# A change to a kernel

A Trainium2 kernel in Tile for eight cores. Each change is traced through the code before it is run; then its result is given, and at the end why.

## The inputs

From the reference program:

~~~python
D_MODEL = 1024
BATCH = 1
SEQ = 256
DEPTH = 1
N_Q_HEADS = 8
N_KV_HEADS = 4
GQA_GROUP = N_Q_HEADS // N_KV_HEADS
HEAD_DIM = 128
WINDOW = 128
BLOCK = 128
N_HALO = -(-WINDOW // BLOCK)
NEG_INF = -1e30
CONV_CH = D_MODEL
CONV_WIDTH = 31
CONV_PAD = (CONV_WIDTH - 1) // 2
CONV_IN_W = 2 * CONV_CH
Q_W = N_Q_HEADS * HEAD_DIM
KV_W = N_KV_HEADS * HEAD_DIM
GATE_W = 2 * D_MODEL
Q_OFF = CONV_IN_W
K_OFF = Q_OFF + Q_W
V_OFF = K_OFF + KV_W
G_OFF = V_OFF + KV_W
IN_WIDTH = G_OFF + GATE_W
N_GROUPS = 4
EXPERTS_PER_GROUP = 8
N_EXPERTS = N_GROUPS * EXPERTS_PER_GROUP
TOP_K = 2
EXPERT_HIDDEN = D_MODEL // 4
LN_EPS = 1e-5
DEEPNORM_ALPHA = (2.0 * DEPTH) ** 0.25
DEEPNORM_BETA = (8.0 * DEPTH) ** -0.25
kernel_name = "hybrid_conv_swa_hmoe_encoder"
_drawn_inputs = setup_float32
def setup_float32(seed: int = 0) -> dict:
    key = jax.random.key(0)
    ks = jax.random.split(key, 24)
    L, D = DEPTH, D_MODEL
    f32 = jnp.float32
    def nrm(k, shape, scale):
        return jax.random.normal(k, shape, f32) * scale
    x = nrm(ks[0], (BATCH, SEQ, D), 1.0)
    w_in = nrm(ks[1], (L, D, IN_WIDTH), D ** -0.5)
    w_in = w_in.at[:, :, V_OFF:V_OFF + KV_W].multiply(DEEPNORM_BETA)
    return {
        "x": x,
        "w_in": w_in,
        "b_gate": nrm(ks[2], (L, GATE_W), 0.02),
        "w_dw": nrm(ks[3], (L, CONV_WIDTH, CONV_CH), CONV_WIDTH ** -0.5),
        "b_dw": nrm(ks[4], (L, CONV_CH), 0.02),
        "conv_ln_g": 1.0 + nrm(ks[5], (L, CONV_CH), 0.02),
        "conv_ln_b": nrm(ks[6], (L, CONV_CH), 0.02),
        "w_conv_proj": nrm(ks[7], (L, CONV_CH, D), CONV_CH ** -0.5),
        "attn_sink": nrm(ks[8], (L, N_Q_HEADS), 0.5),
        "w_attn_proj": nrm(ks[9], (L, Q_W, D), Q_W ** -0.5),
        "w_out": nrm(ks[10], (L, D, D), D ** -0.5 * DEEPNORM_BETA),
        "ln1_g": 1.0 + nrm(ks[11], (L, D), 0.02),
        "ln1_b": nrm(ks[12], (L, D), 0.02),
        "w_router_group": nrm(ks[13], (L, D, N_GROUPS), D ** -0.5),
        "b_router_group": nrm(ks[14], (L, N_GROUPS), 0.01),
        "w_router_expert": nrm(ks[15], (L, D, N_EXPERTS), D ** -0.5),
        "b_router_expert": nrm(ks[16], (L, N_EXPERTS), 0.01),
        "w_gate_up": nrm(ks[17], (L, N_EXPERTS, D, 2 * EXPERT_HIDDEN), D ** -0.5),
        "w_down": nrm(ks[18], (L, N_EXPERTS, EXPERT_HIDDEN, D), EXPERT_HIDDEN ** -0.5 * DEEPNORM_BETA),
        "ln2_g": 1.0 + nrm(ks[19], (L, D), 0.02),
        "ln2_b": nrm(ks[20], (L, D), 0.02),
    }
def setup_float32(seed=0):
    import zlib
    import numpy as np
    out = dict(_drawn_inputs(seed))
    spreads = {}
    factors = {'b_gate': 8.0,
     'b_dw': 7.782,
     'conv_ln_g': 8.0,
     'conv_ln_b': 8.0,
     'attn_sink': 42.046,
     'b_router_group': 5.963,
     'b_router_expert': 17.347,
     'ln2_g': 8.122,
     'ln2_b': 8.38}
    for name, (base, spread) in spreads.items():
        noise = np.random.default_rng([zlib.crc32(name.encode()), seed]).standard_normal(out[name].shape)
        drawn = base * np.exp(spread * noise) if base else spread * noise
        out[name] = __import__('jax').numpy.asarray(drawn.astype(out[name].dtype))
    for name, factor in factors.items():
        out[name] = (out[name] * factor).astype(out[name].dtype)
    return out
def setup_inputs():
    return {k: jnp.asarray(v).astype(jnp.bfloat16) for k, v in setup_float32(0).items()}
~~~

## The kernel

This version passes the check below. Parts that the changes do not touch are left out, as marked.

~~~python
import numpy as np
import concourse.bass as bass
from concourse import mybir
BF = mybir.dt.bfloat16
HF = mybir.dt.float16
F32 = mybir.dt.float32
I32 = mybir.dt.int32
ACT = mybir.ActivationFunctionType
ALU = mybir.AluOpType
AX = mybir.AxisListType
ET = mybir.EngineType
ALL8 = ("core_a", "core_b", "hbm")
ALPHA = 2.0 ** 0.25
EPS = 1e-5
GROUPS = [list(range(8))]
CAP = 64
def input_shard_spec():
    return {
        "w_dw": (None, None, ALL8),
        "b_dw": (None, ALL8),
        "w_conv_proj": (None, None, ALL8),
        "w_attn_proj": (None, None, ALL8),
        "w_out": (None, ALL8, None),
        "attn_sink": (None, ALL8),
    }
def kernel(tc, ins, outs):
# ... lines 27 to 31 left out
    def after(inst, dep):
        tc.add_manual_dep(
            inst.ins, dep.ins.name,
            mybir.DependencyInfo(mybir.DependencyClass.Sync, mybir.DependencyReason.DATA),
            reason="keep the DMA queues free for the exchange",
        )
    with (
        tc.tile_pool(name="sb", bufs=1) as sb,
        tc.tile_pool(name="wk", bufs=3) as wk,
        tc.tile_pool(name="ov", bufs=1) as ov,
        tc.tile_pool(name="ps", bufs=4, space=bass.MemoryType.PSUM) as ps,
        tc.tile_pool(name="psb", bufs=1, space=bass.MemoryType.PSUM) as psb,
    ):
        def S(shape, dt, name):
            return sb.tile(shape, dt, name=name)
        def G(shape, dt, name):
            return ps.tile(shape, dt, name=name, tag="g")
        def B4(i, shape, dt, name):
            return psb.tile(shape, dt, name=name, tag=f"b{i}")
        h_rx = S([128, 2, 128], HF, "h_rx")
# ... lines 52 to 55 left out
        x1t = [S([128, 8, 128], HF, f"x1t{b}") for b in range(2)]
        mk = S([128, 2, 4], BF, "mk")
        cw = S([128, 2, 4], F32, "cw")
# ... lines 59 to 64 left out
        ):
            (sem_h, sem_st, sem_s, sem_o, sem_y0, sem_y1, sem_x, sem_k, sem_c, sem_m0, sem_m1, sem_f0, sem_f1) = cc.sems
            def bcast(dst, src, sem, **kw):
                n = cc.remote_dma_broadcast_einops(dst, src, remote_sem=sem, **kw)
                return n, cc.last_trigger
# ... lines 70 to 72 left out
            V = S([16, 256], BF, "V")
# ... lines 74 to 79 left out
            nc.scalar.dma_start(out=V[0:15, 64:192], in_=ins["w_dw"][0, 1:31:2, :])
            def wslice(off, name, parts=1, dep=None):
                t = S([128, 8, 128], BF, name)
                w = 8 // parts
                for i in range(parts):
                    d = nc.sync.dma_start(out=t[:, i * w:(i + 1) * w, :], in_=w_in[:, i * w:(i + 1) * w, bass.ds(off, 128)])
                    if dep is not None and i == 0:
                        after(d, dep)
                return t
# ... lines 89 to 122 left out
            HP = S([128, 2, 288], HF, "HP")
# ... lines 124 to 127 left out
            id2 = S([128, 64], BF, "id2")
            nc.vector.tensor_add(id2[:], ident[:, 0:64], ident[:, 64:128])
            warm = G([128, 512], F32, "warm")
            for i in range(5):
                nc.tensor.matmul(warm[:], lhsT=onesf[:, 0:128], rhs=onesf[:], start=True, stop=True)
            xT = S([128, 8, 256], BF, "xT")
            tps = []
# ... lines 135 to 149 left out
            DG = [S([128, 16, 64], BF, f"DG{h}") for h in range(2)]
            def diag(eng, h, a, b):
                eng.tensor_tensor(
                    out=DG[h][:, a:b, :], in0=id2[:].unsqueeze(1).to_broadcast([128, b - a, 64]),
                    in1=vT[:, h, a:b].unsqueeze(2).to_broadcast([128, b - a, 64]), op=ALU.mult)
            diag(nc.vector, 0, 0, 16)
            diag(nc.gpsimd, 1, 8, 16)
            diag(nc.vector, 1, 0, 8)
            def proj(w, name):
                p = G([128, 256], F32, name)
                for k in range(8):
                    nc.tensor.matmul(p[:], lhsT=w[:, k, :], rhs=xT[:, k, :], start=(k == 0), stop=(k == 7))
                return p
# ... lines 163 to 168 left out
            for h in range(2):
                r = slice(64 * h, 64 * h + 64)
                nc.vector.scalar_tensor_tensor(out=HP[r, h, 15:271], in0=th[r, :], scalar=1.0, in1=ap_[r, :], op0=ALU.add, op1=ALU.mult)
                q = slice(64 - 64 * h, 128 - 64 * h)
                if h == 0:
                    nc.scalar.copy(HP[q, h, 14:270], HP[r, h, 15:271])
                else:
                    nc.vector.tensor_copy(HP[q, h, 14:270], HP[r, h, 15:271])
            cp = [B4(b, [128, 2, 64], F32, f"cp{b}") for b in range(2)]
            for h in range(2):
                for b in range(2):
# ... lines 180 to 197 left out
            st_tx = S([128, 4], F32, "st_tx")
            jk = S([128, 128], F32, "jk")
            for b in range(2):
                h_done = nc.vector.scalar_tensor_tensor(
                    out=h_tx[:, b, :], in0=cp[b][:].rearrange("p h c -> p (h c)"), scalar=1.0, in1=bdw[:],
                    op0=ALU.mult, op1=ALU.add, accum_out=st_tx[:, b:b + 1])
                if b == 0:
                    h_near = h_done
                nc.scalar.activation(jk[:], h_tx[:, b, :], ACT.Square, accum_out=st_tx[:, 2 + b:3 + b])
            n, h_sent = bcast(h_rx[:].rearrange("p b c -> p (b c)"), h_tx[:].rearrange("p b c -> p (b c)"), sem_h, rearrange="R (S q) f -> S (R q) f")
            cc.wait_inc(sem_h, n, acquire=[h_rx[:]])
            n, _ = bcast(st_rx[:], st_tx[:], sem_st, rearrange="R (S q) f -> S (R q) f")
            cc.wait_inc(sem_st, n, acquire=[st_rx[:]])
            def whole(n, name, pat, dep=None):
                t = S([128, 8, 128], BF, name)
                d = nc.sync.dma_start(out=t[:], in_=ins[n][0].rearrange(pat, k=8))
                if dep is not None:
                    after(d, dep)
                return t
# ... lines 217 to 221 left out
            qp = proj(w_q, "qp")
            qT = S([128, 256], HF, "qT")
            nc.scalar.copy(qT[:], qp[:])
            kp = proj(w_k, "kp")
            kT = S([128, 256], HF, "kT")
            nc.vector.tensor_copy(kT[:], kp[:])
            def ln_stats(sums, squares, nm_):
                sp_ = G([128, 4], F32, nm_ + "sp")
                nc.tensor.matmul(sp_[:, 0:2], lhsT=Qm[:], rhs=sums, start=True, stop=True)
                nc.tensor.matmul(sp_[:, 2:4], lhsT=Qm[:], rhs=squares, start=True, stop=True)
                mu = S([128, 2], F32, nm_ + "mu")
                nc.vector.tensor_copy(mu[:], sp_[:, 0:2])
                va = S([128, 2], F32, nm_ + "va")
                nc.vector.scalar_tensor_tensor(out=va[:], in0=mu[:, 0:2], scalar=-1.0, in1=mu[:, 0:2], op0=ALU.mult, op1=ALU.mult)
                vb = S([128, 2], F32, nm_ + "vb")
                nc.vector.scalar_tensor_tensor(out=vb[:], in0=va[:], scalar=EPS, in1=sp_[:, 2:4], op0=ALU.add, op1=ALU.add)
                rs = S([128, 2], F32, nm_ + "rs")
                nc.gpsimd.tensor_tensor(out=rs[:], in0=vb[:], in1=mhalf[:], op=ALU.pow)
                return mu, rs
            def ln_center(z, mu, gi, nm_):
                zc = S([128, 2, 128], F32, nm_ + "zc")
                for b in range(2):
                    nc.vector.scalar_tensor_tensor(out=zc[:, b, :], in0=z[:, b, :], scalar=mu[:, b:b + 1], in1=gb[:, gi, :], op0=ALU.subtract, op1=ALU.mult)
                return zc
            def ln_out(zc, rs, gi, out_ap, b):
                return nc.vector.scalar_tensor_tensor(out=out_ap, in0=zc[:, b, :], scalar=rs[:, b:b + 1], in1=gb[:, gi + 1, :], op0=ALU.mult, op1=ALU.add)
            for i in range(2):
                gbp = B4(2 + i, [128, 3, 128], F32, f"gbp{i}")
                nc.tensor.matmul(gbp[:].rearrange("p i c -> p (i c)"), lhsT=sj[:], rhs=gbc[:, 3 * i:3 * i + 3, :].rearrange("p i c -> p (i c)"), start=True, stop=True)
                nc.scalar.copy(gb[:, 3 * i:3 * i + 3, :], gbp[:])
            mu, rs = ln_stats(st_rx[:, 0:2], st_rx[:, 2:4], "cl")
            zc = ln_center(h_rx, mu, 0, "cl")
            sp = G([128, 2, 256], F32, "sp")
            for b in range(2):
                nc.tensor.matmul(sp[:, b, :], lhsT=qT[:, b * 128:(b + 1) * 128], rhs=kT[:], start=True, stop=True)
            vp = G([128, 2, 128], F32, "vp")
            for b in range(2):
                for k in range(8):
                    nc.tensor.matmul(vp[:, b, :], lhsT=xT[:, k, b * 128:(b + 1) * 128], rhs=w_v[:, k, :], start=(k == 0), stop=(k == 7))
            v_sb = S([128, 2, 128], HF, "v_sb")
            nc.scalar.copy(v_sb[:], vp[:])
            sc = S([128, 2, 256], F32, "sc")
            mx = S([128, 2], F32, "mx")
            nm = S([128, 2], F32, "nm")
            pe = S([128, 2, 256], HF, "pe")
            den = S([128, 2], F32, "den")
            es = S([128, 2], F32, "es")
            dg = S([128, 2, 128], HF, "dg")
            def scores(b):
                nc.vector.tensor_tensor_reduce(out=sc[:, b, :], in0=sp[:, b, :], in1=bias[:, b, :], scale=128.0 ** -0.5, scalar=sink[:, 0:1], op0=ALU.add, op1=ALU.max, accum_out=mx[:, b:b + 1])
                nc.vector.tensor_scalar(out=nm[:, b:b + 1], in0=mx[:, b:b + 1], scalar1=-1.0, scalar2=None, op0=ALU.mult)
# ... lines 273 to 286 left out
            stp = G([128, 2, 128], HF, "stp")
            s_tx = S([128, 8, 16, 2], HF, "s_tx")
            for b in range(2):
                s_near = nc.vector.scalar_tensor_tensor(out=s2[:, b, :], in0=ht[:, b, :], scalar=1.0, in1=hn[:, b, :], op0=ALU.add, op1=ALU.mult)
                nc.tensor.transpose(stp[:, b, :], s2[:, b, :], identh[:])
                nc.scalar.activation(pe[:, b, :], sc[:, b, :], ACT.Exp, bias=nm[:, b:b + 1], accum_out=den[:, b:b + 1])
            nc.vector.tensor_scalar(
                out=s_tx[:].rearrange("c j q b -> c b j q"), in0=stp[:].rearrange("c b (j q) -> c b j q", q=16),
                scalar1=0.5, scalar2=None, op0=ALU.mult)
            n, s_sent = bcast(s_all[:], s_tx[:].rearrange("c j q b -> c j (q b)"), sem_s, repeat="R p k t -> S p R k t")
            cc.wait_inc(sem_s, n, acquire=[s_all[:]])
# ... lines 298 to 334 left out
            E = S([128, 8 * 144], BF, "E")
# ... lines 336 to 346 left out
            for e in range(4):
# ... lines 348 to 351 left out
                for i in range(2):
                    pieces.append((wdn[e][:, i:i + 1, :], src, e, slice(i, i + 1)))
            def load_experts(k, dep=None):
                for i in range(k):
                    if not pieces:
                        return
                    dst, src, e, sl = pieces.pop(0)
                    d = nc.sync.dma_start(out=dst, in_=src[bass.ds(pid + 8 * e, 1)][0, :, sl, :])
                    if i == 0 and dep is not None:
                        after(d, dep)
            load_experts(1)
            def keep_warm(k, lhsT, rhs):
                w = G([128, 512], F32, "kw")
                for i in range(k):
                    nc.tensor.matmul(w[:, 0:rhs.shape[-1]], lhsT=lhsT, rhs=rhs, start=True, stop=True)
            keep_warm(3, o_tx[:, 0:128], wo[:, 0:512])
            cop = G([128, 8, 32], F32, "cop")
            for k in range(8):
                nc.tensor.matmul(cop[:], lhsT=wcp[:, k, :], rhs=s_all[:, :, k, :], start=(k == 0), stop=(k == 7))
            mix = [S([128, 256], HF, f"mix{i}") for i in range(2)]
            nc.vector.scalar_tensor_tensor(out=mix[0][:], in0=tg[0][:], scalar=1.0, in1=cop[:].rearrange("p a b -> p (a b)"), op0=ALU.add, op1=ALU.mult)
            yp = [B4(i, [128, 512], F32, f"yp{i}") for i in range(4)]
            def w_out(i):
                mv = mix[i][:].rearrange("c (p b) -> c b p", b=2)
                for hf in range(2):
                    for b in range(2):
                        nc.tensor.matmul(yp[2 * hf + b][:], lhsT=mv[:, b, :], rhs=wo[:, hf * 512:hf * 512 + 512], start=(i == 0), stop=(i == 1))
            w_out(0)
            aop = G([128, 256], F32, "aop")
            for k in range(8):
                nc.tensor.matmul(aop[:], lhsT=wap[:, k, :], rhs=o_all[:, k, :], start=(k == 0), stop=(k == 7))
            nc.vector.scalar_tensor_tensor(out=mix[1][:], in0=tg[1][:], scalar=1.0, in1=aop[:], op0=ALU.add, op1=ALU.mult)
            w_out(1)
            def exchange(bk, tx, rx, sems, scale):
                for hf in range(2):
                    s0 = scale if isinstance(scale, float) else scale[:, 0:1]
                    s1 = scale if isinstance(scale, float) else scale[:, 1:2]
                    nc.scalar.activation(tx[hf][:, 0, :], bk[2 * hf][:], ACT.Copy, scale=s0)
                    e = nc.vector.tensor_scalar(out=tx[hf][:, 1, :], in0=bk[2 * hf + 1][:], scalar1=s1, scalar2=None, op0=ALU.mult)
                    if hf == 0:
                        near = e
                    n, t = bcast(rx[hf][:].rearrange("p b j c -> p (b j c)"), tx[hf][:].rearrange("p b c -> p (b c)"), sems[hf], rearrange="R (S q) f -> S (R q) f")
                    cc.wait_inc(sems[hf], n, acquire=[rx[hf][:]])
                return near
            y_tx = [S([128, 2, 512], HF, f"y_tx{i}") for i in range(2)]
            y_sent = exchange(yp, y_tx, y_rx, [sem_y0, sem_y1], 0.5)
            load_experts(5, y_sent)
            def fold(rx, res, nm_):
                fp = G([128, 2, 128], F32, nm_)
                nc.tensor.matmul(fp[:], lhsT=identh[:], rhs=res[:], start=True, stop=False)
                for j in range(8):
                    nc.tensor.matmul(fp[:], lhsT=E[:, j * 128:(j + 1) * 128], rhs=rx[j // 4][:, :, j % 4, :], start=False, stop=(j == 7))
                sm = S([128, 2], F32, nm_ + "sm")
                nc.vector.tensor_reduce(out=sm[:], in_=fp[:], axis=AX.X, op=ALU.add)
                sq = S([128, 2], F32, nm_ + "sq")
                for b in range(2):
                    nc.scalar.activation(jk[:], fp[:, b, :], ACT.Square, accum_out=sq[:, b:b + 1])
                return fp, sm, sq
            keep_warm(8, mix[1][:, 0:128], wo[:, 0:512])
            fp, sm, sq = fold(y_rx, xoa, "f1")
            mu, rs = ln_stats(sm[:], sq[:], "l1")
            keep_warm(4, mix[1][:, 0:128], wo[:, 0:512])
            zc = ln_center(fp, mu, 2, "l1")
            x1h = S([128, 2, 128], HF, "x1h")
            n = 0
            for b in range(2):
# ... lines 418 to 421 left out
                n += k
            cc.wait_inc(sem_x, n, acquire=[x1t[0][:], x1t[1][:]])
            load_experts(1, x_near)
            x1T = S([128, 8, 2, 16], HF, "x1T")
# ... lines 426 to 447 left out
            n, k_sent = bcast(mk[:], k_tx[:].rearrange("p e g -> p (e g)"), sem_k, rearrange="R (b q) (S g) -> S (R q) b g", sizes={"b": 2, "q": 16})
            cc.wait_inc(sem_k, n, acquire=[mk[:]])
            load_experts(99, k_near)
            keep_warm(8, x1h[:, 1, :], wo[:, 0:512])
            nmx = S([32, 2], F32, "nmx")
            nc.vector.tensor_scalar(out=nmx[:, 0:1], in0=top[:, 0:1], scalar1=-1.0, scalar2=None, op0=ALU.mult)
            nc.vector.tensor_scalar(out=nmx[:, 1:2], in0=gmax[:], scalar1=-1.0, scalar2=None, op0=ALU.mult)
            ex = S([32, 32], F32, "ex")
            nc.scalar.activation(ex[:], emf, ACT.Exp, bias=nmx[:, 0:1])
            gex = S([32, 4], F32, "gex")
            ss = S([32, 2], F32, "ss")
            nc.scalar.activation(gex[:], lp[:, 0:4], ACT.Exp, bias=nmx[:, 1:2], accum_out=ss[:, 1:2])
            exm = S([32, 32], F32, "exm")
            nc.vector.scalar_tensor_tensor(out=exm[:], in0=emf, scalar=top[:, 1:2], in1=ex[:], op0=ALU.is_ge, op1=ALU.mult, accum_out=ss[:, 0:1])
            pp = G([128, 2, 4], F32, "pp")
            nc.tensor.matmul(pp[:], lhsT=tri[:], rhs=mk[:], start=True, stop=False, skip_group_check=True)
            nc.tensor.matmul(pp[:, 1, :], lhsT=onesf[:, 0:128], rhs=mk[:, 0, :], start=False, stop=True, skip_group_check=True)
            cnt = G([128, 4], F32, "cnt")
# ... lines 466 to 471 left out
            P = [S([128, 2, 2, CAP], BF, f"P{t}") for t in range(2)]
# ... lines 473 to 475 left out
            rr = S([32, 1], F32, "rr")
            nc.vector.tensor_mul(rr[:], ss[:, 0:1], ss[:, 1:2])
            nc.vector.reciprocal(rr[:], rr[:])
            c_tx = S([32, 8, 4], F32, "c_tx")
            nc.vector.tensor_scalar(out=c_tx[:].rearrange("p e g -> p g e"), in0=exm[:].rearrange("p (g e) -> p g e", e=8), scalar1=rr[:, 0:1], scalar2=0.5, op0=ALU.mult, op1=ALU.mult)
            n, c_sent = bcast(cw[:], c_tx[:].rearrange("p e g -> p (e g)"), sem_c, rearrange="R (b q) (S g) -> S (R q) b g", sizes={"b": 2, "q": 16})
            cc.wait_inc(sem_c, n, acquire=[cw[:]])
            xa1 = S([128, 2, 128], HF, "xa1")
            nc.scalar.activation(xa1[:], x1h[:], ACT.Copy, scale=ALPHA)
            ci = S([128, 5], I32, "ci")
            wtok = S([128, 2], F32, "wtok")
            xg = [S([128, 8, 2 * CAP], HF, f"xg{t}") for t in range(2)]
            for t in range(2):
                for hf in range(2):
# ... lines 490 to 493 left out
                    if hf == 0:
                        nc.vector.tensor_copy(xg[t][:, 0:4, :], gps[:])
                    else:
                        nc.scalar.copy(xg[t][:, 4:8, :], gps[:])
                if t == 0:
                    nc.vector.tensor_copy(ci[:, 0:4], cnt[:])
                    nc.vector.tensor_reduce(out=ci[:, 4:5], in_=ci[:, 0:4], axis=AX.X, op=ALU.max)
                    nc.vector.tensor_reduce(out=wtok[:], in_=cw[:], axis=AX.X, op=ALU.add)
            def swiglu(g, u, n, tag, wk=wk):
                t = wk.tile([128, 2, n], F32, name="mt", tag="mt" + tag)
                nc.scalar.activation(t[:], g, ACT.Tanh, scale=0.5)
                a1 = wk.tile([128, 2, n], F32, name="ma", tag="ma" + tag)
                nc.vector.scalar_tensor_tensor(out=a1[:], in0=t[:], scalar=1.0, in1=g, op0=ALU.add, op1=ALU.mult)
                act = wk.tile([128, 2, n], HF, name="act", tag="act" + tag)
                nc.vector.tensor_mul(act[:], a1[:], u)
                return act
            def gate_up(e, xs, tag=""):
                gu = G([128, 4, CAP], F32, f"gu{e}" + tag)
                for j in range(4):
                    for k in range(8):
                        nc.tensor.matmul(gu[:, j, :], lhsT=wgu[e][:, k, j * 128:(j + 1) * 128], rhs=xs[:, k, :], start=(k == 0), stop=(k == 7))
                return swiglu(gu[:, 0:2, :], gu[:, 2:4, :], CAP, tag)
            mp = [B4(i, [128, 512], F32, f"mp{i}") for i in range(4)]
            PT = [S([128, 2, 128], BF, f"PT{t}") for t in range(2)]
            def down_pair(t, acts):
                ys = [S([128, 512], HF, f"ys{t}{hf}") for hf in range(2)]
                for hf in range(2):
                    ysl = G([128, 512], F32, f"ysl{t}{hf}")
                    for hb in range(2):
                        for i in range(2):
                            nc.tensor.matmul(ysl[CAP * i:CAP * i + CAP, :], lhsT=acts[i][:, hb, :], rhs=wdn[2 * t + i][:, hb, hf * 512:hf * 512 + 512],
                                             start=(hb == 0), stop=(hb == 1), skip_group_check=True)
                    if hf == 0:
                        nc.vector.tensor_copy(ys[hf][:], ysl[:])
                    else:
                        nc.scalar.copy(ys[hf][:], ysl[:])
                return ys
            def scatter(pt, ys, start, stop):
                for hf in range(2):
                    for b in range(2):
                        nc.tensor.matmul(mp[2 * hf + b][:], lhsT=pt[:, b, :], rhs=ys[hf][:], start=start, stop=stop, skip_group_check=True)
# ... lines 535 to 540 left out
            acts.append(gate_up(1, xg[0][:, :, CAP:2 * CAP]))
            acts.append(gate_up(2, xg[1][:, :, 0:CAP]))
            ys0 = down_pair(0, acts[0:2])
            scatter(PT[0], ys0, True, False)
            REST = 256 - CAP
            def overflow(e):
                pw = ov.tile([128, 2], F32, name="pw", tag="pw")
                nc.vector.tensor_scalar(out=pw[:], in0=pos[:, :, bass.ds(e, 1)].rearrange("p b o -> p (b o)"), scalar1=-float(CAP), scalar2=None, op0=ALU.add)
                Pw = ov.tile([128, 2, REST], BF, name="Pw", tag="Pw")
                nc.vector.tensor_tensor(out=Pw[:], in0=pw[:].unsqueeze(2).to_broadcast([128, 2, REST]), in1=slot[:, 0:REST].unsqueeze(1).to_broadcast([128, 2, REST]), op=ALU.is_equal)
                xw = ov.tile([128, 8, REST], HF, name="xw", tag="xw")
                for kk in range(4):
                    gw = G([128, 2, REST], F32, "gw")
                    for k in range(2):
                        for b in range(2):
                            nc.tensor.matmul(gw[:, k, :], lhsT=x1t[b][:, 2 * kk + k, :], rhs=Pw[:, b, :], start=(b == 0), stop=(b == 1))
                    nc.vector.tensor_copy(xw[:, 2 * kk:2 * kk + 2, :], gw[:])
                half = []
                for i in range(2):
                    gu = G([128, 2, REST], F32, f"guw{i}")
                    for j in range(2):
                        for k in range(8):
                            nc.tensor.matmul(gu[:, j, :], lhsT=wgu_all[:, bass.ds(e, 1), k, (2 * i + j) * 128:(2 * i + j + 1) * 128].rearrange("p o n -> p (o n)"), rhs=xw[:, k, :], start=(k == 0), stop=(k == 7))
                    half.append(gu)
                aw = swiglu(half[0][:], half[1][:], REST, "w", ov)
                for i, (a, w) in enumerate(((0, 128), (128, REST - 128))):
                    ptw = G([w, 2, 128], BF, f"ptw{i}")
                    for b in range(2):
                        nc.tensor.transpose(ptw[:, b, :], Pw[:, b, a:a + w], ident[:])
                    PTw = ov.tile([w, 2, 128], BF, name=f"PTw{i}", tag=f"PTw{i}")
                    nc.scalar.copy(PTw[:], ptw[:])
                    yw = [ov.tile([w, 512], HF, name=f"yw{i}{hf}", tag=f"yw{i}{hf}") for hf in range(2)]
                    for hf in range(2):
                        yl = G([w, 512], F32, f"yl{i}")
                        for hb in range(2):
                            nc.tensor.matmul(yl[:], lhsT=aw[:, hb, a:a + w], rhs=wdn_all[:, bass.ds(e, 1), hb, hf * 512:hf * 512 + 512].rearrange("p o n -> p (o n)"), start=(hb == 0), stop=(hb == 1))
                        nc.vector.tensor_copy(yw[hf][:], yl[:])
                    scatter(PTw, yw, False, False)
            n_max = nc.values_load(ci[0:1, 4:5], min_val=0, max_val=256)
            with tc.If(n_max > CAP):
                with tc.For_i(0, 4) as e:
                    n_e = nc.values_load(ci[0:1, bass.ds(e, 1)], min_val=0, max_val=256)
                    with tc.If(n_e > CAP):
                        overflow(e)
            acts.append(gate_up(3, xg[1][:, :, CAP:2 * CAP]))
            ys1 = down_pair(1, acts[2:4])
            scatter(PT[1], ys1, False, True)
            m_tx = [S([128, 2, 512], HF, f"m_tx{i}") for i in range(2)]
            exchange(mp, m_tx, m_rx, [sem_m0, sem_m1], wtok)
            keep_warm(8, PT[1][:, 0, :], ys1[0][:])
            fp, sm, sq = fold(m_rx, xa1, "f2")
            mu, rs = ln_stats(sm[:], sq[:], "l2")
            zc = ln_center(fp, mu, 4, "l2")
            x2 = S([128, 2, 128], BF, "x2")
            for b in range(2):
                ln_out(zc, rs, 4, x2[:, b, :], b)
                sem = (sem_f0, sem_f1)[b]
                n, _ = bcast(f_all[b][:], x2[:, b, :], sem, repeat="R (j q) c -> S (R q) j c", sizes={"q": 16})
# ... lines 599 to 603 left out
~~~

## The check

Each version is built for the chip and then run in the instruction-level simulator with its race detector on. The run must end, and the outputs must be finite and agree with the reference within bounds. A version can fail by a data race, a semaphore race, a deadlock, NaN or inf, wrong values, a read of memory that it has not written, or a refusal by the build. The simulator fills memory that was never written with NaN and refuses most reads of bytes that still belong to an earlier tile. Tile gives a tile its slot at its first write; tiles of one tag take their slots in the order in which the code first writes them, while other ready work may be reordered; a deadlock over slots is found when the kernel is built.

## Change 1, to the kernel above

~~~diff
--- before.py
+++ after.py
@@ -128,7 +128,7 @@
             id2 = S([128, 64], BF, "id2")
             nc.vector.tensor_add(id2[:], ident[:, 0:64], ident[:, 64:128])
             warm = G([128, 512], F32, "warm")
-            for i in range(5):
+            for i in range(4):
                 nc.tensor.matmul(warm[:], lhsT=onesf[:, 0:128], rhs=onesf[:], start=True, stop=True)
             xT = S([128, 8, 256], BF, "xT")
             tps = []
@@ -170,10 +170,7 @@
                 r = slice(64 * h, 64 * h + 64)
                 nc.vector.scalar_tensor_tensor(out=HP[r, h, 15:271], in0=th[r, :], scalar=1.0, in1=ap_[r, :], op0=ALU.add, op1=ALU.mult)
                 q = slice(64 - 64 * h, 128 - 64 * h)
-                if h == 0:
-                    nc.scalar.copy(HP[q, h, 14:270], HP[r, h, 15:271])
-                else:
-                    nc.vector.tensor_copy(HP[q, h, 14:270], HP[r, h, 15:271])
+                nc.vector.tensor_copy(HP[q, h, 14:270], HP[r, h, 15:271])
             cp = [B4(b, [128, 2, 64], F32, f"cp{b}") for b in range(2)]
             for h in range(2):
                 for b in range(2):
@@ -198,11 +195,9 @@
             st_tx = S([128, 4], F32, "st_tx")
             jk = S([128, 128], F32, "jk")
             for b in range(2):
-                h_done = nc.vector.scalar_tensor_tensor(
+                h_near = nc.vector.scalar_tensor_tensor(
                     out=h_tx[:, b, :], in0=cp[b][:].rearrange("p h c -> p (h c)"), scalar=1.0, in1=bdw[:],
                     op0=ALU.mult, op1=ALU.add, accum_out=st_tx[:, b:b + 1])
-                if b == 0:
-                    h_near = h_done
                 nc.scalar.activation(jk[:], h_tx[:, b, :], ACT.Square, accum_out=st_tx[:, 2 + b:3 + b])
             n, h_sent = bcast(h_rx[:].rearrange("p b c -> p (b c)"), h_tx[:].rearrange("p b c -> p (b c)"), sem_h, rearrange="R (S q) f -> S (R q) f")
             cc.wait_inc(sem_h, n, acquire=[h_rx[:]])
@@ -222,6 +217,11 @@
             qp = proj(w_q, "qp")
             qT = S([128, 256], HF, "qT")
             nc.scalar.copy(qT[:], qp[:])
+            def affine(i):
+                gbp = B4(2 + i, [128, 3, 128], F32, f"gbp{i}")
+                nc.tensor.matmul(gbp[:].rearrange("p i c -> p (i c)"), lhsT=sj[:], rhs=gbc[:, 3 * i:3 * i + 3, :].rearrange("p i c -> p (i c)"), start=True, stop=True)
+                nc.scalar.copy(gb[:, 3 * i:3 * i + 3, :], gbp[:])
+            affine(0)
             kp = proj(w_k, "kp")
             kT = S([128, 256], HF, "kT")
             nc.vector.tensor_copy(kT[:], kp[:])
@@ -241,16 +241,12 @@
             def ln_center(z, mu, gi, nm_):
                 zc = S([128, 2, 128], F32, nm_ + "zc")
                 for b in range(2):
-                    nc.vector.scalar_tensor_tensor(out=zc[:, b, :], in0=z[:, b, :], scalar=mu[:, b:b + 1], in1=gb[:, gi, :], op0=ALU.subtract, op1=ALU.mult)
+                    nc.vector.scalar_tensor_tensor(out=zc[:, b, :], in0=z[b], scalar=mu[:, b:b + 1], in1=gb[:, gi, :], op0=ALU.subtract, op1=ALU.mult)
                 return zc
             def ln_out(zc, rs, gi, out_ap, b):
                 return nc.vector.scalar_tensor_tensor(out=out_ap, in0=zc[:, b, :], scalar=rs[:, b:b + 1], in1=gb[:, gi + 1, :], op0=ALU.mult, op1=ALU.add)
-            for i in range(2):
-                gbp = B4(2 + i, [128, 3, 128], F32, f"gbp{i}")
-                nc.tensor.matmul(gbp[:].rearrange("p i c -> p (i c)"), lhsT=sj[:], rhs=gbc[:, 3 * i:3 * i + 3, :].rearrange("p i c -> p (i c)"), start=True, stop=True)
-                nc.scalar.copy(gb[:, 3 * i:3 * i + 3, :], gbp[:])
             mu, rs = ln_stats(st_rx[:, 0:2], st_rx[:, 2:4], "cl")
-            zc = ln_center(h_rx, mu, 0, "cl")
+            zc = ln_center([h_rx[:, b, :] for b in range(2)], mu, 0, "cl")
             sp = G([128, 2, 256], F32, "sp")
             for b in range(2):
                 nc.tensor.matmul(sp[:, b, :], lhsT=qT[:, b * 128:(b + 1) * 128], rhs=kT[:], start=True, stop=True)
@@ -260,6 +256,7 @@
                     nc.tensor.matmul(vp[:, b, :], lhsT=xT[:, k, b * 128:(b + 1) * 128], rhs=w_v[:, k, :], start=(k == 0), stop=(k == 7))
             v_sb = S([128, 2, 128], HF, "v_sb")
             nc.scalar.copy(v_sb[:], vp[:])
+            affine(1)
             sc = S([128, 2, 256], F32, "sc")
             mx = S([128, 2], F32, "mx")
             nm = S([128, 2], F32, "nm")
@@ -287,10 +284,10 @@
             stp = G([128, 2, 128], HF, "stp")
             s_tx = S([128, 8, 16, 2], HF, "s_tx")
             for b in range(2):
-                s_near = nc.vector.scalar_tensor_tensor(out=s2[:, b, :], in0=ht[:, b, :], scalar=1.0, in1=hn[:, b, :], op0=ALU.add, op1=ALU.mult)
+                nc.vector.scalar_tensor_tensor(out=s2[:, b, :], in0=ht[:, b, :], scalar=1.0, in1=hn[:, b, :], op0=ALU.add, op1=ALU.mult)
                 nc.tensor.transpose(stp[:, b, :], s2[:, b, :], identh[:])
                 nc.scalar.activation(pe[:, b, :], sc[:, b, :], ACT.Exp, bias=nm[:, b:b + 1], accum_out=den[:, b:b + 1])
-            nc.vector.tensor_scalar(
+            s_near = nc.vector.tensor_scalar(
                 out=s_tx[:].rearrange("c j q b -> c b j q"), in0=stp[:].rearrange("c b (j q) -> c b j q", q=16),
                 scalar1=0.5, scalar2=None, op0=ALU.mult)
             n, s_sent = bcast(s_all[:], s_tx[:].rearrange("c j q b -> c j (q b)"), sem_s, repeat="R p k t -> S p R k t")
@@ -359,59 +356,57 @@
                     d = nc.sync.dma_start(out=dst, in_=src[bass.ds(pid + 8 * e, 1)][0, :, sl, :])
                     if i == 0 and dep is not None:
                         after(d, dep)
-            load_experts(1)
+            load_experts(3)
             def keep_warm(k, lhsT, rhs):
                 w = G([128, 512], F32, "kw")
                 for i in range(k):
                     nc.tensor.matmul(w[:, 0:rhs.shape[-1]], lhsT=lhsT, rhs=rhs, start=True, stop=True)
-            keep_warm(3, o_tx[:, 0:128], wo[:, 0:512])
             cop = G([128, 8, 32], F32, "cop")
             for k in range(8):
                 nc.tensor.matmul(cop[:], lhsT=wcp[:, k, :], rhs=s_all[:, :, k, :], start=(k == 0), stop=(k == 7))
-            mix = [S([128, 256], HF, f"mix{i}") for i in range(2)]
+            mix = [S([128, 256], HF, f"mix{i}") for i in range(3)]
             nc.vector.scalar_tensor_tensor(out=mix[0][:], in0=tg[0][:], scalar=1.0, in1=cop[:].rearrange("p a b -> p (a b)"), op0=ALU.add, op1=ALU.mult)
-            yp = [B4(i, [128, 512], F32, f"yp{i}") for i in range(4)]
-            def w_out(i):
-                mv = mix[i][:].rearrange("c (p b) -> c b p", b=2)
-                for hf in range(2):
-                    for b in range(2):
-                        nc.tensor.matmul(yp[2 * hf + b][:], lhsT=mv[:, b, :], rhs=wo[:, hf * 512:hf * 512 + 512], start=(i == 0), stop=(i == 1))
-            w_out(0)
             aop = G([128, 256], F32, "aop")
             for k in range(8):
                 nc.tensor.matmul(aop[:], lhsT=wap[:, k, :], rhs=o_all[:, k, :], start=(k == 0), stop=(k == 7))
             nc.vector.scalar_tensor_tensor(out=mix[1][:], in0=tg[1][:], scalar=1.0, in1=aop[:], op0=ALU.add, op1=ALU.mult)
-            w_out(1)
+            nc.vector.tensor_add(mix[2][:], mix[0][:], mix[1][:])
+            yp = [B4(i, [128, 512], F32, f"yp{i}") for i in range(4)]
+            mv = mix[2][:].rearrange("c (p b) -> c b p", b=2)
+            for hf in range(2):
+                for b in range(2):
+                    nc.tensor.matmul(yp[2 * hf + b][:], lhsT=mv[:, b, :], rhs=wo[:, hf * 512:hf * 512 + 512], start=True, stop=True)
             def exchange(bk, tx, rx, sems, scale):
                 for hf in range(2):
                     s0 = scale if isinstance(scale, float) else scale[:, 0:1]
                     s1 = scale if isinstance(scale, float) else scale[:, 1:2]
-                    nc.scalar.activation(tx[hf][:, 0, :], bk[2 * hf][:], ACT.Copy, scale=s0)
-                    e = nc.vector.tensor_scalar(out=tx[hf][:, 1, :], in0=bk[2 * hf + 1][:], scalar1=s1, scalar2=None, op0=ALU.mult)
-                    if hf == 0:
-                        near = e
+                    near = nc.scalar.activation(tx[hf][:, 0, :], bk[2 * hf][:], ACT.Copy, scale=s0)
+                    nc.vector.tensor_scalar(out=tx[hf][:, 1, :], in0=bk[2 * hf + 1][:], scalar1=s1, scalar2=None, op0=ALU.mult)
                     n, t = bcast(rx[hf][:].rearrange("p b j c -> p (b j c)"), tx[hf][:].rearrange("p b c -> p (b c)"), sems[hf], rearrange="R (S q) f -> S (R q) f")
                     cc.wait_inc(sems[hf], n, acquire=[rx[hf][:]])
                 return near
             y_tx = [S([128, 2, 512], HF, f"y_tx{i}") for i in range(2)]
             y_sent = exchange(yp, y_tx, y_rx, [sem_y0, sem_y1], 0.5)
-            load_experts(5, y_sent)
+            load_experts(6, y_sent)
             def fold(rx, res, nm_):
-                fp = G([128, 2, 128], F32, nm_)
-                nc.tensor.matmul(fp[:], lhsT=identh[:], rhs=res[:], start=True, stop=False)
-                for j in range(8):
-                    nc.tensor.matmul(fp[:], lhsT=E[:, j * 128:(j + 1) * 128], rhs=rx[j // 4][:, :, j % 4, :], start=False, stop=(j == 7))
+                fp = [G([128, 128], F32, nm_ + str(b)) for b in range(2)]
+                for b in range(2):
+                    nc.tensor.matmul(fp[b][:], lhsT=identh[:], rhs=res[:, b, :], start=True, stop=False)
+                for h in range(2):
+                    for b in range(2):
+                        for j in range(4):
+                            nc.tensor.matmul(fp[b][:], lhsT=E[:, (4 * h + j) * 128:(4 * h + j + 1) * 128], rhs=rx[h][:, b, j, :], start=False, stop=(h == 1 and j == 3))
                 sm = S([128, 2], F32, nm_ + "sm")
-                nc.vector.tensor_reduce(out=sm[:], in_=fp[:], axis=AX.X, op=ALU.add)
                 sq = S([128, 2], F32, nm_ + "sq")
                 for b in range(2):
-                    nc.scalar.activation(jk[:], fp[:, b, :], ACT.Square, accum_out=sq[:, b:b + 1])
+                    nc.vector.tensor_reduce(out=sm[:, b:b + 1], in_=fp[b][:], axis=AX.X, op=ALU.add)
+                    nc.scalar.activation(jk[:], fp[1 - b][:], ACT.Square, accum_out=sq[:, 1 - b:2 - b])
                 return fp, sm, sq
-            keep_warm(8, mix[1][:, 0:128], wo[:, 0:512])
+            keep_warm(7, mix[1][:, 0:128], wo[:, 0:512])
             fp, sm, sq = fold(y_rx, xoa, "f1")
             mu, rs = ln_stats(sm[:], sq[:], "l1")
             keep_warm(4, mix[1][:, 0:128], wo[:, 0:512])
-            zc = ln_center(fp, mu, 2, "l1")
+            zc = ln_center([t[:] for t in fp], mu, 2, "l1")
             x1h = S([128, 2, 128], HF, "x1h")
             n = 0
             for b in range(2):
@@ -448,7 +443,7 @@
             n, k_sent = bcast(mk[:], k_tx[:].rearrange("p e g -> p (e g)"), sem_k, rearrange="R (b q) (S g) -> S (R q) b g", sizes={"b": 2, "q": 16})
             cc.wait_inc(sem_k, n, acquire=[mk[:]])
             load_experts(99, k_near)
-            keep_warm(8, x1h[:, 1, :], wo[:, 0:512])
+            keep_warm(5, x1h[:, 1, :], wo[:, 0:512])
             nmx = S([32, 2], F32, "nmx")
             nc.vector.tensor_scalar(out=nmx[:, 0:1], in0=top[:, 0:1], scalar1=-1.0, scalar2=None, op0=ALU.mult)
             nc.vector.tensor_scalar(out=nmx[:, 1:2], in0=gmax[:], scalar1=-1.0, scalar2=None, op0=ALU.mult)
@@ -457,6 +452,7 @@
             gex = S([32, 4], F32, "gex")
             ss = S([32, 2], F32, "ss")
             nc.scalar.activation(gex[:], lp[:, 0:4], ACT.Exp, bias=nmx[:, 1:2], accum_out=ss[:, 1:2])
+            nc.scalar.activation(jk[0:32, 0:4], gex[:], ACT.Silu)
             exm = S([32, 32], F32, "exm")
             nc.vector.scalar_tensor_tensor(out=exm[:], in0=emf, scalar=top[:, 1:2], in1=ex[:], op0=ALU.is_ge, op1=ALU.mult, accum_out=ss[:, 0:1])
             pp = G([128, 2, 4], F32, "pp")
@@ -477,12 +473,14 @@
             nc.vector.tensor_mul(rr[:], ss[:, 0:1], ss[:, 1:2])
             nc.vector.reciprocal(rr[:], rr[:])
             c_tx = S([32, 8, 4], F32, "c_tx")
-            nc.vector.tensor_scalar(out=c_tx[:].rearrange("p e g -> p g e"), in0=exm[:].rearrange("p (g e) -> p g e", e=8), scalar1=rr[:, 0:1], scalar2=0.5, op0=ALU.mult, op1=ALU.mult)
+            nc.vector.tensor_scalar(out=c_tx[:].rearrange("p e g -> p g e"), in0=exm[:].rearrange("p (g e) -> p g e", e=8), scalar1=rr[:, 0:1], scalar2=None, op0=ALU.mult)
             n, c_sent = bcast(cw[:], c_tx[:].rearrange("p e g -> p (e g)"), sem_c, rearrange="R (b q) (S g) -> S (R q) b g", sizes={"b": 2, "q": 16})
             cc.wait_inc(sem_c, n, acquire=[cw[:]])
             xa1 = S([128, 2, 128], HF, "xa1")
             nc.scalar.activation(xa1[:], x1h[:], ACT.Copy, scale=ALPHA)
-            ci = S([128, 5], I32, "ci")
+            ci = S([128, 2], I32, "ci")
+            thr = S([128, 3], F32, "thr")
+            nc.gpsimd.iota(thr[:], pattern=[[CAP, 3]], base=CAP, channel_multiplier=0, allow_small_or_imprecise_dtypes=True)
             wtok = S([128, 2], F32, "wtok")
             xg = [S([128, 8, 2 * CAP], HF, f"xg{t}") for t in range(2)]
             for t in range(2):
@@ -496,16 +494,16 @@
                     else:
                         nc.scalar.copy(xg[t][:, 4:8, :], gps[:])
                 if t == 0:
-                    nc.vector.tensor_copy(ci[:, 0:4], cnt[:])
-                    nc.vector.tensor_reduce(out=ci[:, 4:5], in_=ci[:, 0:4], axis=AX.X, op=ALU.max)
-                    nc.vector.tensor_reduce(out=wtok[:], in_=cw[:], axis=AX.X, op=ALU.add)
+                    over = S([128, 4, 3], F32, "over")
+                    nc.vector.tensor_tensor(out=over[:], in0=cnt[:].unsqueeze(2).to_broadcast([128, 4, 3]), in1=thr[:].unsqueeze(1).to_broadcast([128, 4, 3]), op=ALU.is_gt)
+                    nc.vector.tensor_reduce(out=ci[:, 0:1], in_=over[:], axis=AX.XY, op=ALU.add)
+                    nc.vector.tensor_tensor(out=over[:, :, 1], in0=over[:, :, 0], in1=slot[:, 0:4], op=ALU.mult)
+                    nc.vector.tensor_reduce(out=ci[:, 1:2], in_=over[:, :, 1], axis=AX.X, op=ALU.add)
             def swiglu(g, u, n, tag, wk=wk):
                 t = wk.tile([128, 2, n], F32, name="mt", tag="mt" + tag)
-                nc.scalar.activation(t[:], g, ACT.Tanh, scale=0.5)
-                a1 = wk.tile([128, 2, n], F32, name="ma", tag="ma" + tag)
-                nc.vector.scalar_tensor_tensor(out=a1[:], in0=t[:], scalar=1.0, in1=g, op0=ALU.add, op1=ALU.mult)
+                nc.scalar.activation(t[:], g, ACT.Silu)
                 act = wk.tile([128, 2, n], HF, name="act", tag="act" + tag)
-                nc.vector.tensor_mul(act[:], a1[:], u)
+                nc.vector.tensor_mul(act[:], t[:], u)
                 return act
             def gate_up(e, xs, tag=""):
                 gu = G([128, 4, CAP], F32, f"gu{e}" + tag)
@@ -542,55 +540,54 @@
             acts.append(gate_up(2, xg[1][:, :, 0:CAP]))
             ys0 = down_pair(0, acts[0:2])
             scatter(PT[0], ys0, True, False)
-            REST = 256 - CAP
-            def overflow(e):
+            def overflow(e, i):
                 pw = ov.tile([128, 2], F32, name="pw", tag="pw")
-                nc.vector.tensor_scalar(out=pw[:], in0=pos[:, :, bass.ds(e, 1)].rearrange("p b o -> p (b o)"), scalar1=-float(CAP), scalar2=None, op0=ALU.add)
-                Pw = ov.tile([128, 2, REST], BF, name="Pw", tag="Pw")
-                nc.vector.tensor_tensor(out=Pw[:], in0=pw[:].unsqueeze(2).to_broadcast([128, 2, REST]), in1=slot[:, 0:REST].unsqueeze(1).to_broadcast([128, 2, REST]), op=ALU.is_equal)
-                xw = ov.tile([128, 8, REST], HF, name="xw", tag="xw")
-                for kk in range(4):
-                    gw = G([128, 2, REST], F32, "gw")
-                    for k in range(2):
-                        for b in range(2):
-                            nc.tensor.matmul(gw[:, k, :], lhsT=x1t[b][:, 2 * kk + k, :], rhs=Pw[:, b, :], start=(b == 0), stop=(b == 1))
-                    nc.vector.tensor_copy(xw[:, 2 * kk:2 * kk + 2, :], gw[:])
-                half = []
-                for i in range(2):
-                    gu = G([128, 2, REST], F32, f"guw{i}")
-                    for j in range(2):
-                        for k in range(8):
-                            nc.tensor.matmul(gu[:, j, :], lhsT=wgu_all[:, bass.ds(e, 1), k, (2 * i + j) * 128:(2 * i + j + 1) * 128].rearrange("p o n -> p (o n)"), rhs=xw[:, k, :], start=(k == 0), stop=(k == 7))
-                    half.append(gu)
-                aw = swiglu(half[0][:], half[1][:], REST, "w", ov)
-                for i, (a, w) in enumerate(((0, 128), (128, REST - 128))):
-                    ptw = G([w, 2, 128], BF, f"ptw{i}")
+                nc.vector.tensor_scalar(out=pw[:], in0=pos[:, :, bass.ds(e, 1)].rearrange("p b o -> p (b o)"), scalar1=-float(CAP * i), scalar2=None, op0=ALU.add)
+                Pw = ov.tile([128, 2, CAP], BF, name="Pw", tag="Pw")
+                nc.vector.tensor_tensor(out=Pw[:], in0=pw[:].unsqueeze(2).to_broadcast([128, 2, CAP]), in1=slot[:, 0:CAP].unsqueeze(1).to_broadcast([128, 2, CAP]), op=ALU.is_equal)
+                xw = ov.tile([128, 8, CAP], HF, name="xw", tag="xw")
+                gw = G([128, 8, CAP], F32, "gw")
+                for k in range(8):
                     for b in range(2):
-                        nc.tensor.transpose(ptw[:, b, :], Pw[:, b, a:a + w], ident[:])
-                    PTw = ov.tile([w, 2, 128], BF, name=f"PTw{i}", tag=f"PTw{i}")
-                    nc.scalar.copy(PTw[:], ptw[:])
-                    yw = [ov.tile([w, 512], HF, name=f"yw{i}{hf}", tag=f"yw{i}{hf}") for hf in range(2)]
-                    for hf in range(2):
-                        yl = G([w, 512], F32, f"yl{i}")
-                        for hb in range(2):
-                            nc.tensor.matmul(yl[:], lhsT=aw[:, hb, a:a + w], rhs=wdn_all[:, bass.ds(e, 1), hb, hf * 512:hf * 512 + 512].rearrange("p o n -> p (o n)"), start=(hb == 0), stop=(hb == 1))
+                        nc.tensor.matmul(gw[:, k, :], lhsT=x1t[b][:, k, :], rhs=Pw[:, b, :], start=(b == 0), stop=(b == 1))
+                nc.vector.tensor_copy(xw[:], gw[:])
+                gu = G([128, 4, CAP], F32, "guw")
+                for j in range(4):
+                    for k in range(8):
+                        nc.tensor.matmul(gu[:, j, :], lhsT=wgu_all[:, bass.ds(e, 1), k, j * 128:(j + 1) * 128].rearrange("p o n -> p (o n)"), rhs=xw[:, k, :], start=(k == 0), stop=(k == 7))
+                ptw = G([CAP, 2, 128], BF, "ptw")
+                for b in range(2):
+                    nc.tensor.transpose(ptw[:, b, :], Pw[:, b, :], ident[:])
+                PTw = ov.tile([CAP, 2, 128], BF, name="PTw", tag="PTw")
+                nc.vector.tensor_copy(PTw[:], ptw[:])
+                aw = swiglu(gu[:, 0:2, :], gu[:, 2:4, :], CAP, "w", ov)
+                yw = [ov.tile([CAP, 512], HF, name=f"yw{hf}", tag=f"yw{hf}") for hf in range(2)]
+                for hf in range(2):
+                    yl = G([CAP, 512], F32, f"yl{hf}")
+                    for hb in range(2):
+                        nc.tensor.matmul(yl[:], lhsT=aw[:, hb, :], rhs=wdn_all[:, bass.ds(e, 1), hb, hf * 512:hf * 512 + 512].rearrange("p o n -> p (o n)"), start=(hb == 0), stop=(hb == 1))
+                    if hf == 0:
                         nc.vector.tensor_copy(yw[hf][:], yl[:])
-                    scatter(PTw, yw, False, False)
-            n_max = nc.values_load(ci[0:1, 4:5], min_val=0, max_val=256)
-            with tc.If(n_max > CAP):
-                with tc.For_i(0, 4) as e:
-                    n_e = nc.values_load(ci[0:1, bass.ds(e, 1)], min_val=0, max_val=256)
-                    with tc.If(n_e > CAP):
-                        overflow(e)
+                    else:
+                        nc.scalar.copy(yw[hf][:], yl[:])
+                scatter(PTw, yw, False, False)
+            extra = nc.values_load(ci[0:1, 0:1], min_val=0, max_val=12)
+            with tc.If(extra == 1):
+                overflow(nc.values_load(ci[0:1, 1:2], min_val=0, max_val=3), 1)
+            with tc.If(extra > 1):
+                for i in range(1, 4):
+                    with tc.For_i(0, 4) as e:
+                        overflow(e, i)
             acts.append(gate_up(3, xg[1][:, :, CAP:2 * CAP]))
             ys1 = down_pair(1, acts[2:4])
             scatter(PT[1], ys1, False, True)
+            nc.vector.tensor_reduce(out=wtok[:], in_=cw[:], axis=AX.X, op=ALU.add)
             m_tx = [S([128, 2, 512], HF, f"m_tx{i}") for i in range(2)]
             exchange(mp, m_tx, m_rx, [sem_m0, sem_m1], wtok)
-            keep_warm(8, PT[1][:, 0, :], ys1[0][:])
+            keep_warm(6, PT[1][:, 0, :], ys1[0][:])
             fp, sm, sq = fold(m_rx, xa1, "f2")
             mu, rs = ln_stats(sm[:], sq[:], "l2")
-            zc = ln_center(fp, mu, 4, "l2")
+            zc = ln_center([t[:] for t in fp], mu, 4, "l2")
             x2 = S([128, 2, 128], BF, "x2")
             for b in range(2):
                 ln_out(zc, rs, 4, x2[:, b, :], b)
~~~

### Trace

1. Hunks in order.
 - The warm loop goes from 5 to 4 matmuls.
 - The `HP` shifted copy is on VectorE for both halves.
 - `h_near` is the b=1 instruction.
 - `gbp` is split into `affine(0)` (tag b2) and `affine(1)` (tag b3), at two places.
 - `ln_center` takes a list of APs.
 - `s_near` is the write of `s_tx`.
 - `load_experts` counts go 1→3 and 5→6.
 - One `keep_warm(3)` is removed.
 - `mix[2]` replaces the two accumulating `w_out` passes.
 - `exchange` returns the ScalarE instruction of hf=1.
 - `fold` uses two G tiles (tag g, 4 slots).
 - A dummy Silu writes `jk`.
 - The factor 0.5 leaves `c_tx`.
 - `ci`, `thr` and `over` are new or reshaped.
 - `swiglu` uses Silu.
 - `overflow` works in chunks of 64.
 - `wtok` is computed later.

2. `HP`: for h=0, r is 0..63 and q is 64..127, so the copy reads the lower half and writes the upper half, one SBUF input. The printed h=1 branch already made the mirrored move on VectorE. The source was written by the preceding VectorE instruction, and Tile orders that read after write. Columns 14:270 stay inside 288.

3. Are the inputs of `affine(0)` defined at its new place? It reads `sj` and `gbc` and writes `gb`. The printed stretch from `qp` to the old loop defines none of them, so all three were made above `qp`. `affine(0)` fills gb rows 0..2 and `affine(1)` rows 3..5. The first reader, `ln_center(..., 0, "cl")`, needs row 0, and its `ln_out` needs row 1. "l1" needs rows 2 and 3, "l2" rows 4 and 5. All follow their writers in the code.

4. Tags b2 and b3: each `gbp` is released by its `nc.scalar.copy`, which depends only on its own matmul. The later `yp2` and `yp3` take those slots after it. [128,3,128] F32 is 1536 bytes, within one bank. No cycle forms in the printed lines.

5. Moved dependences: `h_near`, `s_near` and the value that `exchange` returns become later instructions. Could a load gated on them be needed by them? The y-exchange activation reads `yp`, which needs `mix[2]` and `wo`; the six expert pieces are issued after it and feed only `gate_up`, `down_pair` and `overflow`. No cycle there. The uses of `h_near` and `s_near` are in left-out lines, after their definitions.

6. `mix[2]` is mix[0]+mix[1], and by linearity one matmul by `wo` equals the two accumulated ones, up to one fp16 rounding. `mix` has three tiles, so index 2 exists. Each `yp` bank takes one matmul with `start=True`, so it clears and overwrites.

7. `fold`: fp0 and fp1 are [128,128] F32, 512 bytes each, in separate banks. Per b: identity with start=True; h=0, j=0..3; h=1, j=0..3, stop at j=3. That is nine matmuls. E block (4h+j) with `rx[h][:, b, j, :]` matches the old j//4, j%4 pairing: h=1, j=0 gives block 4 with rx[1] block 0. The two groups interleave; the Trainium skill's PSUM page says a second `first_mm` in the same bank and quadrant would break an open group, but these are different banks.

8. Statistics: b=0 sums fp0 on VectorE and squares fp1 on ScalarE into `sq[:, 1:2]`; b=1 does the reverse into `sq[:, 0:1]`. Both columns of `sm` and `sq` are filled. Any same-bank meeting of two engines within one tile is serialized by Tile.

9. Slots of tag g around "f1": kw, fp0, fp1, l1sp fill the four. The second kw reuses the first kw's slot, whose matmuls precede on TensorE. `fp0` is released by `ln_center`, which needs `l1sp` copied out and gb. At "f2": kw, f20, f21, l2sp. No slot waits on a later first write.

10. Silu: formerly (tanh(g/2)+1)·g = 2·silu(g), times u, corrected by 0.5 in `c_tx`. Now silu(g)·u with no 0.5. `wtok` sums `cw`, so the main and overflow paths, both through `swiglu`, keep the same scale. The dummy writes `jk[0:32, 0:4]` from `gex`, written just above; `jk` is scratch.

11. `thr` is 64,128,192, [128,3] F32 written by GpSimd in SBUF. `over` compares `cnt` (the only PSUM input) with `thr`: both [128,4,3]. The XY sum has at most 4·3=12, matching `max_val=12`. Then `over[:, :, 1]` takes over[:, :, 0]·slot[:, 0:4], on distinct columns, after the sum read it. Its X sum goes to `ci[:, 1:2]`.

12. Is the add into I32 `ci` accepted? The addends are exact 0/1 or small integers, so the value is exact. Whether the builder objects to an integer output of an add reduction is not settled by any printed line, and lines 27 to 31 are left out. The Trainium skill does not say. It remains a risk, not a finding.

13. Branches: extra=0 means no count above 64. extra=1 means exactly one expert has 65..128, so chunk i=1 completes it, and `ci[:, 1]` is its index if slot counts from 0; the definition of `slot` is left out. Old code matched `pos-CAP` against slot[0:192], new code matches `pos-64i` against slot[0:64] for i=1..3: the same 192 positions. extra>1 runs all four experts at i=1,2,3; an empty chunk has a zero Pw and silu(0)·0=0, adding zero. An index beyond 3 arises only with extra>1, where it is not loaded.

14. Overflow shapes: gw is 8·64·4=2048 bytes, one bank; each k group closes at b=1 before the next k starts. guw is 1024 bytes. ptw is [64,2,128] BF from a BF Pw. yl is [64,512] with lhsT aw[:,hb,:] of 64 columns. `scatter(PTw, yw, False, False)` adds with K=64 onto `mp`, whose bits the first `scatter(PT[0], ys0, True, False)` set. ov tags are reused in code order.

15. `wtok` after the last scatter: `cw` is acquired by `cc.wait_inc(sem_c, ...)` well before, and `exchange(mp, ..., wtok)` follows. No printed reader comes earlier.

16. Weighing: no certain fault was met. The riskiest new access is `ci` (an integer reduction and a runtime expert index), closed for values by `max_val=12` and the condition `extra == 1`. The next riskiest is the doubled `fp` tiles, closed by the four-slot count in step 9. Forecast: it should pass, the remaining doubt being a builder refusal.

Verdict before the run: it passes the check (chance of passing: 73 in 100).

### Result

The version was refused by the build.

~~~text
ValueError: Not accumulating in float32! This might be a precision bug. Fix or silence `with nc.allow_low_precision(reason=...):`
~~~

## Trying a fix

Step 12 named this risk. `ValueError: Not accumulating in float32!` fits the `ALU.add` reductions into I32 columns `ci[:, 0:1]` and `ci[:, 1:2]`. Both sums need an F32 destination, followed by a plain conversion, because `values_load` still reads the integers.

~~~diff
--- before.py
+++ after.py
@@ -497,7 +497,9 @@
                     over = S([128, 4, 3], F32, "over")
                     nc.vector.tensor_tensor(out=over[:], in0=cnt[:].unsqueeze(2).to_broadcast([128, 4, 3]), in1=thr[:].unsqueeze(1).to_broadcast([128, 4, 3]), op=ALU.is_gt)
-                    nc.vector.tensor_reduce(out=ci[:, 0:1], in_=over[:], axis=AX.XY, op=ALU.add)
+                    cif = S([128, 2], F32, "cif")
+                    nc.vector.tensor_reduce(out=cif[:, 0:1], in_=over[:], axis=AX.XY, op=ALU.add)
                     nc.vector.tensor_tensor(out=over[:, :, 1], in0=over[:, :, 0], in1=slot[:, 0:4], op=ALU.mult)
-                    nc.vector.tensor_reduce(out=ci[:, 1:2], in_=over[:, :, 1], axis=AX.X, op=ALU.add)
+                    nc.vector.tensor_reduce(out=cif[:, 1:2], in_=over[:, :, 1], axis=AX.X, op=ALU.add)
+                    nc.vector.tensor_copy(ci[:], cif[:])
             def swiglu(g, u, n, tag, wk=wk):
                 t = wk.tile([128, 2, n], F32, name="mt", tag="mt" + tag)
~~~

Both additions now end in F32, and the whole of `ci` is written by one conversion before either `values_load`. The sums are whole numbers of at most 12, so the conversion is exact. The new tile takes 8 bytes of data per partition. The other printed sums already end in F32. What the refusal may have hidden is the runtime expert index, the three loops under `extra > 1`, or a `slot` that does not count from 0. A pass is more likely than not. Chance of passing: 80 in 100.

The patched version passed the check.

The pass confirms that both sums into the F32 `cif`, converted once into `ci`, satisfy the build, and that the outputs stay within bounds; the patched version was not run on a chip. The patch cures the fault for the check and gives up no part of the change, at the price of one small tile and one copy. The result does not show which arm, `extra == 1` or `extra > 1`, any core took, so neither is proven alone.

## Why change 1 failed

The builder refuses a `tensor_reduce` with `op=ALU.add` whose output is not float32, unless the code silences the check with `nc.allow_low_precision(reason=...)`. The message names no line, but the patch changes only where the two sums end and adds one copy. The check looks at the dtype, not at the values: sums this small are exact in either type.

Before the change the kernel also reduced into an I32 `ci`, but with `op=ALU.max`. A maximum accumulates nothing, and the four counts it read were put there by `tensor_copy`. The change swapped the operation to add and kept the integer output.

On a chip. The build refuses this version, so no program exists and nothing reaches a chip.

The trace in hindsight. Step 12 had the right line and asked the right question, then left it as a risk because no printed line settles it. Comparing `op=ALU.max` in the removed line with `op=ALU.add` in the new ones shows that the earlier pass gave no cover for an integer sum. Whether the left-out lines 27 to 31 held a waiver stayed open, but none was printed, so the refusal deserved more weight in the forecast.

Step 16 closed `ci` for values only, and `max_val=12` says nothing about a dtype check. Its forecast of a pass was false, while the doubt it kept, a builder refusal, was the right one.

The refused version never ran, so its result tested nothing in step 13. The patched version kept that selection of chunks and passed, and no second fault showed.

To carry over. When a change adds a sum reduction, or turns a max into one, check the output dtype against the builder's float32 accumulation rule, however small and exact the sums are. If the output is not float32, sum into a float32 tile and convert, or silence the check with a reason where the sums are known to be exact.
